# A change to a kernel

A Trainium2 kernel in Tile. Each change is traced through the code before it is run; then its result is given, and at the end why.

## The inputs

From the reference program:

~~~python
D_MODEL = 1024
BATCH = 1
SEQ = 256
DEPTH = 2
CHUNK = 64
N_MIXERS = 2
MIX_WIDTH = D_MODEL // 2
SGU_CHUNK = 128
SGU_HEADS = 4
SGU_HEAD_DIM = MIX_WIDTH // SGU_HEADS
CONV_WIDTH = 3
N_MEM = 256
XA_HEADS = 4
XA_HEAD_DIM = MIX_WIDTH // XA_HEADS
N_EXPERTS = 16
N_GROUPS = 4
GROUP_SIZE = N_EXPERTS // N_GROUPS
TOP_K = 2
D_EXPERT = D_MODEL // 2
N_A = (DEPTH + 1) // 2
N_B = DEPTH // 2
ALPHA = (2 * DEPTH) ** 0.25
BETA = (8 * DEPTH) ** -0.25
LN_EPS = 1e-5
GLA_HEADS = 4
GLA_DK = 64
GLA_DV = 128
GLA_GATE_RANK = 16
GLA_GATE_TEMP = 16.0
GLA_CHUNK = 64
DIFF_HEADS = 4
DIFF_DK = 64
DIFF_DV = 128
N_BUCKETS = 32
MAX_DISTANCE = 128
MLA_HEADS = 16
MLA_Q_LORA = 256
MLA_KV_LORA = 128
MLA_NOPE = 64
MLA_ROPE = 32
MLA_DV = 64
ROPE_THETA = 10000.0
D_FF = 2816
N_EXPERTS_2 = 8
Q_BLOCK = 128
DEEPNORM_ALPHA = (2 * DEPTH) ** 0.25
DEEPNORM_BETA = (8 * DEPTH) ** -0.25
N_EVEN = (DEPTH + 1) // 2
N_ODD = DEPTH // 2
EVEN_IN = sum(EVEN_IN_WIDTHS)
ODD_OUT = MLA_HEADS * MLA_DV
def setup_inputs(seed=0):
    out = dict(first_inputs(seed))
    for name, value in second_inputs(seed + 1).items():
        if name != "x":
            out[name + "_2"] = value
    return out
def setup_inputs(seed=0):
    import zlib
    import numpy as np
    out = dict(_drawn_inputs(seed))
    spreads = {}
    factors = {'sgu_ln_g': 3.819,
     'sgu_b': 3.033,
     'gla_gate_up_2': 2.756,
     'gla_gate_bias_2': 5.897,
     'gla_norm_gain_2': 8.0,
     'diff_norm_gain_2': 8.0,
     'mla_q_norm_gain_2': 8.0,
     'mla_kv_norm_gain_2': 8.0}
    for name, (base, spread) in spreads.items():
        noise = np.random.default_rng([zlib.crc32(name.encode()), seed]).standard_normal(out[name].shape)
        drawn = base * np.exp(spread * noise) if base else spread * noise
        out[name] = jnp.asarray(drawn.astype(out[name].dtype))
    for name, factor in factors.items():
        out[name] = (out[name] * factor).astype(out[name].dtype)
    return out
~~~

## The kernel

This version passes the check below. Parts that the changes do not touch are left out, as marked.

~~~python
from contextlib import ExitStack
import numpy as np
import concourse.bass as bass
import concourse.tile as tile
from concourse import mybir
from concourse._compat import with_exitstack
F32 = mybir.dt.float32
F32R = mybir.dt.float32r
BF = mybir.dt.bfloat16
I32 = mybir.dt.int32
AF = mybir.ActivationFunctionType
OP = mybir.AluOpType
AX = mybir.AxisListType
ET = mybir.EngineType
PSUM = bass.MemoryType.PSUM
DRAM = bass.MemoryType.DRAM
D = 1024
T = 256
ALPHA = 4.0 ** 0.25
E1, F1, CAP1 = 16, 512, 64
E2, F2, CAP2 = 8, 2816, 128
NSL = F2 // 256
N_RAW, N_HL = 12, 6
# ... lines 24 to 32 stand in the diff
    0, 128, 256, 384, 512, 640, 672, 673, 674, 678, 686)
C_N = 687
P_GLA, P_DIFF, P_Q, P_KV, P_CONV, P_LAM, P_N = 0, 1, 2, 4, 5, 17, 21
def half(i, n=128):
    return slice(i * n, i * n + n)
class Stream:
    def __init__(self, k, chunks, ahead=1, limit=None, room=None):
        self.k, self.chunks, self.ahead = k, chunks, ahead
        self.p_raw, self.p_hl, self.small = room or k.p_raw, k.p_hl, room is not None
        self.loaded, self.done, self.pos, self.pool, self.deep = 0, 0, 0, [], 0
        self.raw, self.ready, self.room = [], [], {}
        self.limit = len(chunks) if limit is None else limit
    def load(self, upto, parts=1):
        k = self.k
        while self.loaded < min(upto, len(self.chunks)):
            src, halves, whole = self.chunks[self.loaded]
            if whole == "narrow":
                raw = k.p_c.tile([128, int(1024 * halves)], F32, name="narrow")
            elif whole == "hl":
                raw = self.p_hl.tile([128, int(1024 * halves)], F32, name="whl", tag="whl")
            else:
                raw = self.p_raw.tile([128, int(1024 * halves)], F32, name="raw", tag="raw")
            src = src() if callable(src) else src
            n = int(1024 * halves) // parts
            for i in range(parts):
                k.nc.sync.dma_start(raw[:, half(i, n)], src[:, half(i, n)])
            self.raw.append((raw, halves, whole))
            self.loaded += 1
    def _split(self):
        k, nc = self.k, self.k.nc
        if self.small:
            src, halves, whole = self.chunks[self.done]
        else:
            self.load(self.done + 1)
            raw, halves, whole = self.raw.pop(0)
        room = self.room.pop(self.done, None)
        self.done += 1
        out, raws = [], []
        n = min(1024, int(1024 * halves))
        for h in range(max(1, int(halves))):
            if self.small:
                r = self.p_raw.tile([128, 1024], F32, name="raw", tag="raw")
# ... lines 75 to 77 left out
            raws.append(r)
            if whole:
                out.append((r, None))
                continue
            hl = room[h] if room else self.p_hl.tile([128, 2, 1024], F32R, name="whl", tag="whl")
            hi, lo = hl[:, 0, :n], hl[:, 1, :n]
            nc.scalar.activation(hi, r, AF.Copy)
            on = nc.gpsimd if h >= 2 - (self.pool[self.done - 1] if self.pool else 0) else nc.vector
            on.tensor_tensor(lo, r, hi, op=OP.subtract)
            out.append((hi, lo))
        self.ready.append((out, raws))
# ... lines 89 to 95 stand in the diff
        self.raws = [r[:, half(j, cols)] for r in raws for j in range(r.shape[-1] // cols)]
        for hi, lo in ready:
            for j in range(hi.shape[-1] // cols):
                s = half(j, cols)
                out.append((hi[:, s], lo[:, s] if lo is not None else None))
        return out
    def prepare(self, n):
        while self.done < min(self.pos + n, self.limit):
            self._split()
    def allow(self, limit):
        self.limit = limit
class Banks:
    def __init__(self, k, banks, pool=None, tags=None):
        self.k, self.banks, self.pool, self.tags, self.n = k, banks, pool, tags, 0
    def tile(self, shape, dt, name, tag=None):
        if self.pool is not None and tag not in self.tags:
            return self.pool.tile(shape, dt, name=name, tag=tag)
        self.n += 1
        return self.k.p_ps.tile(shape, dt, name=name, tag=f"b{self.banks[self.n % len(self.banks)]}")
class Begin:
    def __init__(self, k, stream, limit=None):
        self.k, self.stream, self.limit = k, stream, limit
    def allow(self):
        if self.limit is not None:
            self.stream.allow(self.limit)
    def load(self):
        self.allow()
        self.w = [self.stream.get(256, ahead=0)]
    def more(self):
        self.w.append(self.stream.get(256, ahead=0))
    def mul(self, xt, t, which=(0, 1)):
        k = self.k
        if t == 0:
            pool = Banks(k, (2, 3))
            self.ps = [pool.tile([128, 2, 256], F32, name="begin") for i in range(2)]
            for part in range(2):
                for i in which:
                    for b, (wh, wl) in enumerate(self.w[i]):
                        for x, w in (((xt[0], wh), (xt[0], wl)), ((xt[1], wh),))[part]:
                            k.mm(self.ps[i][:, t], x[:, b, half(t)], w, w is wh and part == b == 0, part == 1 and b == 7)
# ... lines 136 to 138 left out
class BeginWhole(Begin):
    def __init__(self, *args, low=False, all=False):
        super().__init__(*args)
        self.low, self.all = low, all
    def last(self, xf):
        if self.low:
            self.low = Banks(self.k, (0, 1)).tile([128, 256], F32, name="low")
# ... lines 146 to 156 left out
    def __init__(self, k, stream, mt, form, dst, limit=None):
# ... lines 158 to 174 left out
class Kern:
    def __init__(self, ctx, tc, a, upto):
        self.ctx, self.tc, self.nc, self.a, self.upto = ctx, tc, tc.nc, a, upto
        nc = self.nc
        def pool(name, bufs, **kw):
            return ctx.enter_context(tc.tile_pool(name=name, bufs=bufs, **kw))
# ... lines 181 to 184 left out
        self.p_xt = pool("xt", 1)
        self.p_s = pool("small", 2)
        self.p_d = pool("dram", 1, space=DRAM)
        self.p_ps = pool("banks", 1, space=PSUM)
# ... lines 189 to 196 left out
        self.ident = c[:, C_ID:C_ID + 128]
# ... lines 198 to 203 left out
        src = a["rb"]
# ... lines 205 to 214 left out
        self.nc.vector.tensor_tensor(lo, src, hi, op=OP.subtract)
    def warm(self, n, src=None):
        src = self.bf if src is None else src
        ps = self.p_ps.tile([128, 256], F32, name="warm", tag="b3")
        for i in range(n):
            self.mm(ps, src[:, 0:128], src, True, True)
    def mm(self, out, lhsT, rhs, start, stop):
        self.nc.tensor.matmul(out, lhsT, rhs, start=start, stop=stop, skip_group_check=True)
    def mm3(self, out, pairs, start=True, stop=True):
        n = len(pairs)
        for i, ((sh, sl), (mh, ml)) in enumerate(pairs):
# ... lines 226 to 231 left out
    def pair(self, out, jobs, start=True, stop=True):
# ... lines 233 to 235 left out
    def quad(self, out, jobs, start=True, stop=True):
# ... lines 237 to 241 left out
        self.nc.scalar.activation(yh, ps, AF.Copy, scale=gate)
        self.nc.vector.scalar_tensor_tensor(yl, ps, gate, yh, op0=OP.mult, op1=OP.subtract)
        return yh, yl
    def rows(self, x, k, s=slice(None)):
        return x[0][:, k, s], None if x[1] is None else x[1][:, k, s]
    def lin_a(self, w, xt, ps, t, order=None):
        self.mm3(ps, [(self.rows(xt, k, half(t)), w[k]) for k in (order or range(len(w)))])
    def lin_b(self, w, xt, ps, nb=2):
# ... lines 250 to 252 left out
    def new_xt(self):
        xh = self.p_xt.tile([128, 8, 256], F32R, name="xh", tag="xh")
        xl = self.p_xt.tile([128, 8, 256], F32R, name="xl", tag="xl")
        return xh, xl
    def xt_room(self, h):
        return self.p_xt.tile([128, 2, 1024], F32R, name=f"room{h}", tag="xh" if h == 0 else "xl")
    def raw_room(self, h):
        return self.p_raw.tile([128, 2, 1024], F32R, name=f"room{h}", tag="raw")
    def load_act(self, src, xt, stream=None):
        raw = self.p_raw.tile([128, 8, 256], F32, name="xraw", tag="raw")
# ... lines 263 to 268 left out
    def load_ln(self, i, gb=None, by=None):
        if gb is None:
            gb = self.p_raw.tile([128, 2, D], F32, name="lngb", tag="raw")
            gb = gb[:, 0], gb[:, 1]
        src = self.a["lnp"]
        for j in range(2):
            (by or self.nc.sync).dma_start(gb[j], bass.AP(tensor=src.tensor, offset=src.offset + (2 * i + j) * D, ap=[[0, 128], [1, D]]))
        return gb
    def newton(self, rs, v, g, y, t):
# ... lines 278 to 280 left out
        one = v.shape[-1] == 1
# ... lines 282 to 300 left out
        for step in self.newton(out, v, g, y, t):
# ... lines 302 to 318 left out
        held = {}
# ... lines 320 to 343 left out
    def out_proj(self, stream, cat, x, pp, ln, room, begin, order=None, free=False):
        nc = self.nc
        gb = None if free else self.load_ln(ln)
        pre = self.p_x.tile([128, 2, D], F32, name="pre", tag="x")
# ... lines 348 to 358 left out
        if free:
            gb = self.load_ln(ln, [self.p_c.tile([128, D], F32, name="lngb", tag=t) for t in ("lng", "lnb")], nc.scalar)
# ... lines 361 to 366 left out
        def norm(t, *more):
            rs, ms[t] = self.ln_rs(st[:, t])
            self.weave(rs, [lambda: None] + [lambda q=q: first(t, q // 2) if q % 2 == 0 else None for q in range(8)], *more)
# ... lines 370 to 384 left out
    def ln_banks(self, pre, src, gb, pp, begin=None, add=None):
# ... lines 386 to 402 left out
        one = lambda t: [lambda: None] + [lambda q=q: first(t, q // 2) if q % 2 == 0 else None for q in range(8)]
# ... lines 404 to 427 left out
        nc.vector.tensor_reduce(nm, src, axis=AX.X, op=OP.max, negate=True)
# ... lines 429 to 440 left out
        ps = pp.tile([128, 2, 256], F32, name="sc", tag="at")
# ... lines 442 to 457 left out
        ps = {}
# ... lines 459 to 481 left out
    def proj(self, stream, xt, pp, form, dst, j, func=AF.Copy):
        ps = pp.tile([128, 2, 256], F32, name="zps", tag="mm")
# ... lines 484 to 507 left out
        src = a["sgu_gb"]
# ... lines 509 to 614 left out
    def logits(self, stream, xt, pool, pp, n, tag, between=None):
        ps = pp.tile([128, 256], F32, name="rps", tag="mm")
        self.narrow(stream, [x.bitcast(F32) for x in xt], ps, 4)
        self.order(False)
        if between is not None:
# ... lines 620 to 622 left out
        ps = pp.tile([128, 2, n], F32, name="rpt", tag="mm")
# ... lines 624 to 642 left out
    def positions(self, pool, pp, mask, n):
# ... lines 644 to 646 left out
        ps = pp.tile([128, 3, n], F32, name="posps", tag="mm")
        st, on = self.bf[:, 0:128], self.bf[:, 128:256]
# ... lines 649 to 653 left out
        pm = pool.tile([128, 2, n], F32, name="pm")
        nc.vector.scalar_tensor_tensor(pm, ps[:, 0:2, :], 1.0, mask, op0=OP.add, op1=OP.mult)
        nc.vector.tensor_scalar(pm, pm, -1.0, None, op0=OP.add)
        cnt = pool.tile([128, n], F32, name="cnt")
        nc.vector.tensor_copy(cnt, ps[:, 2, :])
        return pm, cnt
    def most(self, pool, cnt):
        big = pool.tile([128, 1], F32, name="big")
        self.nc.vector.tensor_reduce(big, cnt, axis=AX.X, op=OP.max)
        bigi = pool.tile([128, 1], I32, name="bigi")
        self.nc.vector.tensor_copy(bigi, big)
        return bigi
    def token_split(self, x):
        h = self.p_xt.tile([128, 2, D], F32R, name="xth", tag="xh")
        lo = self.p_xt.tile([128, 2, D], F32R, name="xtl", tag="xl")
        for q in range(2):
            for t in range(2):
# ... lines 671 to 677 stand in the diff
            for t in range(2):
# ... lines 679 to 689 stand in the diff
        nc.vector.scalar_tensor_tensor(scr, ps[:, 1, :], 1.0, sT.bitcast(F32), op0=OP.mult, op1=OP.mult, accum_out=gs)
        return sT, gs
    def route1(self, pool, pp, ps):
        nc = self.nc
        sh = [128, 2, 4, 4]
        flat = lambda t: t.rearrange("p t g e -> p t (g e)")
        sc = pool.tile(sh, F32, name="sc")
        self.sigmoid = nc.scalar.activation(flat(sc), ps, AF.Sigmoid)
        sel = pool.tile(sh, F32, name="sel")
        nc.vector.tensor_tensor(flat(sel), flat(sc), self.rbb[:, None, :].to_broadcast([128, 2, E1]), op=OP.add)
        m1, o1 = self.first_max(pool, sel, C_DESC4, sh, "a")
        nc.vector.scalar_tensor_tensor(sel, o1, -1e30, sel, op0=OP.mult, op1=OP.add)
        m2, o2 = self.first_max(pool, sel, C_DESC4, sh, "b")
        nc.vector.tensor_tensor(m1, m1, m2, op=OP.add)
        _, og = self.first_max(pool, m1, C_DESC4, [128, 2, 4], "g")
# ... lines 705 to 707 left out
        cb = pool.tile([128, 2, E1], F32, name="cb")
        nc.vector.tensor_tensor(cb, flat(sc), mask, op=OP.mult)
        s = pool.tile([128, 2], F32, name="gsum")
        nc.vector.tensor_reduce(s, cb, axis=AX.X, op=OP.add)
        nc.vector.reciprocal(s, s)
        nc.vector.tensor_tensor(cb, cb, s[:, :, None].to_broadcast([128, 2, E1]), op=OP.mult)
        pm, cnt = self.positions(pool, pp, mask, E1)
        return cb, pm, cnt
    def turned_hidden(self, h, hh, hl, g, u, pg, tag, after=None):
        nc = self.nc
        with ExitStack() as st:
            if after is not None:
                st.enter_context(self.tc.issue_after(after.ins))
            nc.scalar.activation(h, g, AF.Silu)
        nc.vector.tensor_tensor(h, h, u, op=OP.mult)
        ps = pg.tile([128, 2, 256], F32, name="tb", tag=tag)
        for j in range(2):
            for t in range(2):
                nc.tensor.transpose(ps[:, j, half(t)], h[:, t, half(j)], self.ident)
        self.split(hh, hl, ps)
    def dense1(self, stream, xt, wt, e, halves, acc, pool, pg, py, began=None):
        nc = self.nc
        whole = xt[1] is None
        for f in halves:
# ... lines 732 to 734 left out
            if began is not None:
                began.mul(xt, 1, (1,))
                self.turned_hidden(h, hh, hl, *began.ps, pg, "rg", self.sigmoid)
            else:
                g = []
                for i in range(2):
                    ps = pg.tile([128, 2, 256], F32, name="rg", tag="rg")
                    self.lin_b(stream.get(256), xt, ps)
# ... lines 743 to 756 left out
    def moe1(self, layer, stream, x, xt, fill, began, begin):
        nc, tc = self.nc, self.tc
        pre = self.p_x.tile([128, 2, D], F32, name="pre", tag="x")
        part = lambda e: e == 0 and fill is None
        with ExitStack() as st:
            pool = st.enter_context(tc.tile_pool(name=f"moe{layer}", bufs=1))
            with ExitStack() as st2:
# ... lines 764 to 767 left out
                cb, pm, cnt = self.route1(pool, pp, lg)
# ... lines 769 to 774 left out
                else:
                    dp = st2.enter_context(tc.tile_pool(name=f"d{layer}", bufs=1))
                    pg = st2.enter_context(tc.tile_pool(name=f"dg{layer}", bufs=4, space=PSUM))
# ... lines 778 to 782 left out
            bank = lambda t, c: ya[t][c]
            with ExitStack() as st2:
                w2 = st2.enter_context(tc.tile_pool(name=f"moew{layer}", bufs=2))
                pg, pp = Banks(self, (0, 1)), Banks(self, (2, 3))
                xe, slots, hs, ys = {}, {}, {}, {}
                lo, up = half(0, 64), half(1, 64)
                def gather(es):
                    n = 4
                    S = w2.tile([128, 2, 4, CAP1], F32R, name="S", tag="S", bufs=1)
                    for t in range(2):
                        nc.vector.tensor_tensor(S[:, t, :n], self.iota[:, None, :CAP1].to_broadcast([128, n, CAP1]),
                                                pm[:, t, es[0]:es[0] + n, None].to_broadcast([128, n, CAP1]), op=OP.is_equal)
                    xs = w2.tile([128, 8, 4, CAP1], F32, name="xe", tag="xe", bufs=1)
                    for i, e in enumerate(es):
                        xe[e] = xs[:, :, i]
                    for k in range(8):
                        ps = pp.tile([128, 4, CAP1], F32, name="gps", tag="mm")
                        for i, src in enumerate((xth, xtl)):
                            for t in range(2):
                                self.mm(ps[:, :n], src[:, t, half(k)], S[:, t, :n], i == t == 0, i == t == 1)
                        if k % 2:
                            nc.vector.tensor_copy(xs[:, k, :n], ps[:, :n])
                        else:
                            nc.scalar.activation(xs[:, k, :n], ps[:, :n], AF.Copy)
# ... lines 807 to 822 left out
                def hidden(e, h):
# ... lines 824 to 832 left out
                def down(e):
# ... lines 834 to 839 left out
                    ys[e] = self.slot_out([self.p_c.tile([128, 512], F32R, name="sy", tag=t) for t in ("lng", "lnb")], ps, slots[e][1])
                def scatter(e):
                    for t in range(2):
                        for c in range(2):
                            if e == 0:
                                self.mm(ya[t][c], self.ident, pre[:, t, half(c, 512)], True, False)
                        for i in range(2):
                            for c in range(2):
                                r = half(c, 64)
                                self.mm(ya[t][c], slots[e][0][r, half(t)], ys[e][i][r, :], False, e == E1 - 1 and i == 1)
                    del slots[e], ys[e]
                for e in range(E1 + 1):
# ... lines 852 to 861 left out
                    if e == E1:
                        begin.load()
                        gb = self.load_ln(2 * layer + 1)
# ... lines 865 to 869 left out
    def turned(self, x, pg, tag, whole=False):
# ... lines 871 to 883 left out
        self.nc.vector.tensor_scalar(w, pm, float(cap), None, op0=OP.is_ge)
        self.nc.vector.tensor_tensor(w, w, cb, op=OP.mult)
        return w
    def rest1(self, layer, bank, x, cb, pm, bigi, part):
        nc, tc = self.nc, self.tc
        rv = nc.values_load(bigi[0:1, 0:1], engines=BRANCH, min_val=0, max_val=T)
        with tc.If(rv > CAP1):
            with ExitStack() as st:
                p1 = st.enter_context(tc.tile_pool(name=f"rest{layer}", bufs=1))
                pg, py = Banks(self, (0, 1)), Banks(self, (2, 3))
                room = st.enter_context(tc.tile_pool(name=f"rr{layer}", bufs=2))
# ... lines 895 to 915 left out
        ps = pp.tile([128, 512], F32, name="bps", tag="mm")
        nc.tensor.matmul(ps, rb, self.oh, start=True, stop=True)
# ... lines 918 to 931 left out
    def spread(self, ps, rs, i):
        for t in range(2):
            self.nc.tensor.transpose(ps[:, half(t)], rs[:, i, t:t + 1].to_broadcast([128, 128]), self.ident)
    def even(self, stream, x, xt, began, begin, pool, pp):
# ... lines 936 to 950 left out
        two = [self.p_raw.tile([128, 2, 1024], F32, name=f"room{i}", tag="raw") for i in range(2)]
# ... lines 952 to 968 left out
        def gates():
            ps, tmp = [], [w(), w()]
            for d in range(2):
                ps.append(pp.tile([128, 2, 256], F32, name="glps", tag="at"))
# ... lines 973 to 1010 left out
        def states(b):
            kv = {}
            ps = [pp.tile([128, 3, 128], F32, name="kvps", tag="at") for par in range(2)]
            jobs = [[(d, ck) for d in range(2) for ck in orders[d] if ck % 2 == par] for par in range(2)]
# ... lines 1015 to 1030 left out
        at = {}
        def gla_attn(b):
# ... lines 1033 to 1038 left out
            for h in range(2):
                at[2 * b + h] = pool.tile([128, 2, 2, 128], F32, name="attn", tag="w", bufs=self.nw)
                nc.vector.tensor_tensor(at[2 * b + h], ps[h], msk[:, :, None, :].to_broadcast([128, 2, 2, 128]), op=OP.mult)
        def gla_out(b):
            ps = [pp.tile([128, 256], F32, name="ogps", tag="at") for h in range(2)]
            for t in range(2):
# ... lines 1045 to 1047 left out
                jobs = [(d, ck, ck - 1 if d == 0 else 2 - ck) for d in range(2) for ck in (2 * t, 2 * t + 1)]
                jobs = [j for j in jobs if j[2] >= 0]
# ... lines 1050 to 1146 left out
    def gate_up(self, stream, xt, pool, pg, began=None):
# ... lines 1148 to 1151 left out
            h = pool.tile([128, 2, 256], F32, name="fh", tag="fh")
# ... lines 1153 to 1158 left out
            ps = pg.tile([128, 2, 256], F32, name="fgu", tag="fgu")
# ... lines 1160 to 1163 left out
        h = pool.tile([128, 2, 256], F32, name="fh", tag="fh")
        hh = pool.tile([128, 2, 256], F32R, name="fhh", tag="fhh")
        hl = pool.tile([128, 2, 256], F32R, name="fhl", tag="fhl")
# ... lines 1167 to 1176 left out
    def swiglu(self, stream, xt, pool, pg, ya, began=None, n=NSL):
# ... lines 1178 to 1184 left out
    def four(self, pool):
        return [[pool.tile([128, 512], F32, name=f"fy{t}{h}") for h in range(2)] for t in range(2)]
    def ffn(self, stream, x, xt, began, begin, ln):
        nc, tc = self.nc, self.tc
        pre = self.p_x.tile([128, 2, D], F32, name="pre", tag="x")
        with ExitStack() as st:
            pool = st.enter_context(tc.tile_pool(name="ffn", bufs=2))
            py = st.enter_context(tc.tile_pool(name="ffny", bufs=1, space=PSUM))
# ... lines 1193 to 1195 left out
            gb = self.load_ln(ln)
# ... lines 1197 to 1200 left out
    def odd(self, stream, x, xt, began, begin, pool, pp):
# ... lines 1202 to 1204 left out
        hl = pool.tile([128, 2, 3, 256], F32R, name="room0")
# ... lines 1206 to 1214 left out
        def norm(dst, src, n):
            sums = self.p_s.tile([128, 2], F32, name="rmss")
            sq = pool.tile([128, 2, 256], F32, name="sq", tag="w", bufs=self.nw)
            for t in range(2):
                nc.scalar.activation(sq[:, t, :n], src[:, t], AF.Square, accum_out=sums[:, t:t + 1])
            rs = self.p_s.tile([128, 2], F32, name="rmr2")
            self.rsqrt(rs, sums, 1.0 / n, 1e-6)
            for t in range(2):
                nc.scalar.activation(dst[:, t], src[:, t], AF.Copy, scale=rs[:, t:t + 1])
# ... lines 1224 to 1236 left out
        ps = turn(krt)
# ... lines 1238 to 1299 left out
        return self.out_proj(stream, catT, x, pp, 6, room, begin, free=True)
    def route2(self, pool, w2, pp, ps):
# ... lines 1302 to 1310 left out
        pm, cnt = self.positions(pool, pp, both, E2)
# ... lines 1312 to 1315 left out
        gt = w2.tile(sq, F32, name="gt", tag="sel", bufs=1)
# ... lines 1317 to 1322 left out
        idx = pool.tile([128, n], F32, name="idx")
        nc.vector.tensor_reduce(idx, gt, axis=AX.X, op=OP.add)
        idxi = pool.tile([128, n], I32, name="idxi")
        nc.vector.tensor_copy(idxi, idx)
# ... lines 1327 to 1334 left out
        cb = pool.tile(sh, F32, name="cb")
        nc.vector.tensor_tensor(cb, o1, w1.to_broadcast(sh), op=OP.mult)
        nc.vector.tensor_tensor(lg, o2, ex.to_broadcast(sh), op=OP.mult)
        nc.vector.tensor_tensor(cb, cb, lg, op=OP.add)
        out = [cb, pm]
        sh = [128, 2, n, n]
        tmp = w2.tile(sh, F32, name="permt", tag="sT", bufs=1)
        for name, src, less in (("pms", pm, float(CAP2)), ("cbs", cb, 0.0)):
# ... lines 1343 to 1347 left out
            out.append(o)
        full = pool.tile([128, E2], F32, name="cap")
        nc.vector.memset(full[:, 0:1], float(CAP2 + CAP3))
        cap = full[:, 1:]
        nc.vector.tensor_scalar(cap, rank, float(HEAVY) - 0.5, float(CAP2 - CAP1), op0=OP.is_lt, op1=OP.mult)
        mid = pool.tile([128, n], F32, name="mid")
        nc.vector.tensor_scalar(mid, rank, float(SMALL) - 0.5, float(CAP1 - CAP3), op0=OP.is_lt, op1=OP.mult)
        nc.vector.scalar_tensor_tensor(cap, mid, float(CAP3), cap, op0=OP.add, op1=OP.add)
        over = pool.tile([128, E2], F32, name="over")
        nc.vector.tensor_tensor(over, cnt, full, op=OP.subtract)
        nc.vector.tensor_scalar(over, over, 0.0, None, op0=OP.max)
        return (*out, full, self.most(pool, over))
    def index2(self, r):
        idx, regs = self.ranked
        if r not in regs:
# ... lines 1363 to 1376 stand in the diff
            out += [("up", *j)] if j else []
            out += [("down", *turned)] if turned else []
            turned = None
            if last is not None:
                if isinstance(last[0], int):
                    turned = last
                out.append(("hid" if turned else "down", *last))
            out += [("more", *j)] if j else []
            last = j
        return out
    def chunks2(self, jobs):
        w = self.a["w_moe2"]
        def chunk(r, j):
            if r is None or r == FIRST:
# ... lines 1391 to 1393 left out
            return (lambda: w[bass.ds(self.index2(r), 1), j].rearrange("o p f -> (o p) f")), 2, r >= HEAVY
        c = []
        for step, r, s in self.steps2(jobs):
            if step == "up":
                c += [chunk(r, 2 * s), chunk(r, 2 * s + 1)]
            elif step == "down":
                c.append(chunk(r, 2 * NSL + s))
        return c
    def moe2(self, stream, x, xt, began, ln, out):
        nc, tc = self.nc, self.tc
        pre = self.p_x.tile([128, 2, D], F32, name="pre", tag="x")
        with ExitStack() as st:
            pool = st.enter_context(tc.tile_pool(name="m2", bufs=1))
            w2 = st.enter_context(tc.tile_pool(name="m2w", bufs=2))
            p0 = st.enter_context(tc.tile_pool(name="m2y0", bufs=1, space=PSUM))
            pg, early = Banks(self, (0, 1)), Banks(self, (0, 1))
            lg = self.logits(stream, xt, w2, early, E2, "fh")
            cb, pm, pms, cbs, cap, over = self.route2(pool, w2, early, lg)
            for t in range(2):
                nc.gpsimd.tensor_scalar(pre[:, t], x[:, t], ALPHA, None, op0=OP.mult)
            y0 = self.four(p0)
# ... lines 1415 to 1422 stand in the diff
                    return self.gate_up(stream, xt, w2, pg, began if s == 0 else None)
                ps = pg.tile([128, 2, 256], F32, name="sgu", tag="fgu")
                h = w2.tile([128, 2, 256], F32, name="sh", tag="fh")
                h, t = h[:, 0], h[:, 1, 0:128]
                if r < HEAVY:
                    raws = []
                    for i in range(2):
                        w = stream.get(256)
                        raws.append(stream.raws)
                        self.mm3(ps[:, i, :], [((xe[r][:, k, 0], xe[r][:, k, 1]), w[k]) for k in range(8)])
# ... lines 1433 to 1439 stand in the diff
                        return h, t
                    return h
                ps = ps[:, 0]
                w = enumerate(zip(stream.get(256), stream.get(256)))
                if r < SMALL:
                    self.pair(ps, [(xe[r][:, k], g[0], u[0]) for k, (g, u) in w])
                else:
                    ps, h = ps[:, 0:128], h[:, 0:128]
                    self.quad(ps, [(xe[r][:, k], *(v[0][:, half(j)] for v in (g, u) for j in range(2))) for k, (g, u) in w])
                nc.scalar.activation(h[hi], ps[lo], AF.Silu)
                nc.vector.tensor_tensor(h[hi], h[hi], ps[hi], op=OP.mult)
                return h
            def hid(r, s, h):
                if r < HEAVY:
                    ps = pg.tile([128, 320], F32, name="shT", tag="fgu")
                    tail = None
                    if r == FIRST:
                        h, t = h
                        tail = w2.tile([128, 2, CAP3], F32, name="thT", tag="thT")
                        nc.tensor.transpose(ps[:, 256:], t[hi], self.ident[hi, hi])
                        nc.scalar.activation(tail.rearrange("p j n -> p (j n)"), ps[:, 256:], AF.Copy)
                    for j in range(2):
                        nc.tensor.transpose(ps[:, half(j)], h[:, half(j)], self.ident)
                    ps = ps[:, 0:256].rearrange("p (j n) -> p j n", j=2)
                    hh = w2.tile([128, 2, 128], F32R, name="shh", tag="fhh")
                    hl = w2.tile([128, 2, 128], F32R, name="shl", tag="fhl")
# ... lines 1466 to 1468 left out
                ps = pg.tile([128, 2, n], F32, name="lT", tag="fgu")
                if r < SMALL:
                    for j in range(2):
                        nc.tensor.transpose(ps[:, j, :], h[hi, half(j)], self.ident[hi, hi])
                else:
                    nc.tensor.transpose(ps.rearrange("p j n -> p (j n)"), h[hi], self.ident[hi, hi])
                hT = w2.tile([128, 2, n], F32, name="lhT", tag="fhh")
                nc.scalar.activation(hT, ps, AF.Copy)
                return hT
            def down(r, s, h):
                w = stream.get(1024)
                if r is None:
                    self.dense_down(w, h, y0, s == 0, s == DENSE2 - 1)
                    if s == DENSE2 - 1:
                        for t in range(2):
                            for c in range(2):
                                v = pre[:, t, half(c, 512)]
                                nc.vector.scalar_tensor_tensor(v, y0[t][c], cb[:, t, 0:1], v, op0=OP.mult, op1=OP.add)
                    return
                start, stop = s == (DENSE2 if r == FIRST else 0), s == NSL - 1
# ... lines 1489 to 1499 stand in the diff
                cs = [half(c, 512) for c in range(2)]
                if r < HEAVY:
                    for c in range(2):
                        self.mm3(ys[r][c], [((h[0][:, k, :], h[1][:, k, :]), (w[k][0][:, cs[c]], w[k][1][:, cs[c]])) for k in range(2)],
                                 start=start, stop=stop)
                    if r == FIRST:
                        x = h[2]
                        quarters(ys[TAIL][:, 0:256])
                elif r < SMALL:
                    self.pair(ys[r][0], [(h[:, k], w[k][0][:, cs[0]], w[k][0][:, cs[1]]) for k in range(2)], start, stop)
                else:
                    quarters(ys[r][0][:, 0:256])
                if not stop:
                    return
# ... lines 1514 to 1530 stand in the diff
            def select(r):
                n = size(r)
                if r in small:
                    m = len(small) + 1
                    sel[r] = w2.tile([128, 2, m, n], F32, name="sel", tag="sel", bufs=1)
                    for t in range(2):
                        nc.vector.tensor_tensor(sel[r][:, t], self.iota[:, None, :n].to_broadcast([128, m, n]),
                                                pms[:, t, SMALL + 1:, None].to_broadcast([128, m, n]), op=OP.is_equal)
                    sel[r] = sel[r].rearrange("p t m n -> p t (m n)")
                    t = w2.tile([128, 8, m * n], F32, name="xq", tag="xq", bufs=1)
                    for e in (*small, TAIL):
                        xe[e] = t[:, :, half(e - SMALL, n)]
                    xe["small"] = t
                    return
# ... lines 1545 to 1556 stand in the diff
                for k in range(m):
                    for t in range(2):
                        self.mm(ps[:, k], x[:, t, half(m * q + k)], sel[r][:, t], t == 0, t == 1)
                v = xe["small" if r in small else r][:, half(q, m)]
                if r < HEAVY:
                    self.split(v[:, :, 0], v[:, :, 1], ps)
                else:
                    nc.scalar.activation(v, ps, AF.Copy)
# ... lines 1565 to 1571 stand in the diff
            def scatter(r, t, c):
                ps = pg.tile([128, 512], F32, name="scps", tag="fgu")
                for i in range(2):
# ... lines 1575 to 1638 stand in the diff
            wt = p1.tile([128, 2, E2], F32, name="left", bufs=1)
            for t in range(2):
                nc.vector.tensor_tensor(wt[:, t], pm[:, t], cap, op=OP.is_ge)
# ... lines 1642 to 1648 stand in the diff
                self.swiglu(Stream(self, self.chunks2([(lambda e=e: e, s) for s in todo])), xt, p1, pg, bank, n=len(todo))
                for t in range(2):
                    for c in range(2):
                        v = pre[:, t, half(c, 512)]
                        nc.vector.scalar_tensor_tensor(v, bank[t][c], wt[:, t, e:e + 1], v, op0=OP.mult, op1=OP.add)
            for t in range(2):
                for c in range(2):
                    nc.scalar.activation(bank[t][c], pre[:, t, half(c, 512)], AF.Copy)
    def ln_out(self, pre, bank, gb, out):
        nc = self.nc
        self.order(True)
# ... lines 1660 to 1662 left out
        for t in range(2):
            for c in range(2):
                nc.vector.bn_stats(st[:, t, c, :], bank[t][c])
            a, b = self.ln_rs(st[:, t])
            steps.append(a)
            ms.append(b)
        piece = lambda t, c: pre[:, t, half(c, 512)]
        def centre():
            nc.vector.tensor_scalar(nm, ms[1][0], -1.0, None, op0=OP.mult)
            for c in range(2):
                v = piece(1, c)
                nc.scalar.activation(v, bank[1][c], AF.Identity, bias=nm)
                nc.gpsimd.tensor_tensor(v, v, gb[0][:, half(c, 512)], op=OP.mult)
        def first(c):
            nc.vector.scalar_tensor_tensor(piece(0, c), bank[0][c], ms[0][0], gb[0][:, half(c, 512)], op0=OP.subtract, op1=OP.mult)
        none = lambda: None
        self.weave(steps[1][:1] + [centre] + steps[1][1:], steps[0], [none, none, none, lambda: first(0), none, none, lambda: first(1)])
        for t, c in ((0, 0), (1, 1), (0, 1), (1, 0)):
            v, b = piece(t, c), gb[1][:, half(c, 512)]
# ... lines 1682 to 1689 left out
    def run(self, out):
        nc, tc, a = self.nc, self.tc, self.a
        wd, wh = a["w_dense"], a["w_half"]
        pos = [0, 0]
        narrow = [[(a["w_narrow"][i], 0.25, "narrow")] for i in range(4)]
        def full(n, whole=False):
            pos[0] += n
            return [(wd[i], 2, whole) for i in range(pos[0] - n, pos[0])]
        def small():
            pos[1] += 1
            return [(wh[pos[1] - 1], 1, False)]
# ... lines 1701 to 1708 left out
        def spread(c):
            turn = ["raw"] * N_RAW + ["hl"] * N_HL
            n = len(turn)
            return [(src, halves, turn[i % n] if i < len(c) - N_HL else "raw") for i, (src, halves, whole) in enumerate(c)]
        chunks = full(16) + narrow[0] + full(2) + spread(pipe1(0, False))
# ... lines 1714 to 1754 left out
            mt = tuple(self.p_raw.tile([128, 8, 256], F32R, name=nm, tag="raw") for nm in ("memh", "meml"))
# ... lines 1756 to 1805 left out
    same = j // 64 == i // 64
# ... lines 1807 to 1864 left out
    half = []
# ... lines 1866 to 1911 left out
~~~

## The check

Each version is built for the chip and then run in the instruction-level simulator with its race detector on. The run must end, and the outputs must be finite and agree with the reference within bounds. A version can fail by a data race, a semaphore race, a deadlock, NaN or inf, wrong values, a read of memory that it has not written, or a refusal by the build. The simulator fills memory that was never written with NaN and refuses most reads of bytes that still belong to an earlier tile. Tile gives a tile its slot at its first write; tiles of one tag take their slots in the order in which the code first writes them, while other ready work may be reordered; a deadlock over slots is found when the kernel is built.

## Change 1, to the kernel above

~~~diff
--- before.py
+++ after.py
@@ -24,9 +24,8 @@
 WARM0, WARM = 30, 24
 POOL = tuple(map(int, "0021001000012221112220221210"))
 LAG = 2
-DENSE2, HEAVY, SMALL, CAP3 = 3, 3, 4, 32
+DENSE2, HEAVY, SMALL, CAP3 = 2, 3, 4, 32
 FIRST, TAIL = -1, 7
-SEQ2, AMONG2 = (4, 0, 5, 1, 6, 2, 3), (3, 0, 3, 0, 2, 0, 0)
 RSQ = (1024 / 27) ** 2
 BRANCH = [ET.PE, ET.DVE, ET.Activation, ET.SP]
 C_ID, C_FT, C_BT, C_IOTA, C_ONES, C_SUM4, C_CIDX, C_PIDX, C_DESC4, C_DESC8, C_QIDX = (
@@ -89,7 +88,7 @@
     def get(self, cols, ahead=None):
         self.pos += 1
         self.prepare(self.ahead if ahead is None else ahead)
-        while sum(not c[2] for c in self.chunks[self.pos:self.done]) < self.deep and self.done < min(self.pos + 6, self.limit):
+        while sum(not c[2] for c in self.chunks[self.pos:self.done]) < self.deep and self.done < min(self.pos + 4, self.limit):
             self._split()
         out = []
         ready, raws = self.ready.pop(0)
@@ -671,7 +670,7 @@
                 s = half(q, 512)
                 self.split(h[:, t, s], lo[:, t, s], x[:, t, s])
         return h, lo
-    def slot_rows(self, pool, pp, pm, cb, e, idx, tag="mm", scr="h", bufs=2):
+    def slot_rows(self, pool, pp, pm, cb, e, idx, tag="mm", scr="h", bufs=2, sl="sT"):
         nc = self.nc
         ps = pp.tile([128, 2, 256], F32, name="slps", tag=tag)
         for i, m in enumerate((pm, cb)):
@@ -679,11 +678,11 @@
                 if isinstance(e, int):
                     src = m[:, t, e:e + 1].to_broadcast([128, 128])
                 else:
-                    src = pool.tile([128, 4, 32], F32, name="slsp", tag="slsp", bufs=1)
+                    src = pool.tile([128, 4, 32], F32, name="slsp", tag="sel", bufs=1)
                     nc.vector.tensor_copy(src, m[:, t, e, None].to_broadcast([128, 4, 32]))
                     src = src.rearrange("p a b -> p (a b)")
                 nc.tensor.transpose(ps[:, i, half(t)], src, self.ident)
-        sT = pool.tile([128, 256], F32R, name="sT", tag="sT", bufs=bufs)
+        sT = pool.tile([128, 256], F32R, name="sT", tag=sl, bufs=bufs)
         nc.vector.tensor_scalar(sT, ps[:, 0, :], idx, None, op0=OP.is_equal)
         scr = pool.tile([128, 256], F32, name="slscr", tag=scr, bufs=2)
         gs = pool.tile([128, 1], F32, name="gs", tag="gs")
@@ -1363,14 +1362,12 @@
             regs[r] = self.nc.values_load(idx[0:1, r:r + 1], engines=[ET.SP], min_val=1, max_val=E2 - 1)
         return regs[r]
     def jobs2(self):
-        out = [(None, s) for s in range(DENSE2)]
-        for r, n in zip(SEQ2, AMONG2):
-            at = [(2 * i + 1) * NSL // (2 * n) for i in range(n)]
-            for s in range(NSL):
-                for _ in range(at.count(s)):
-                    out.append((FIRST, DENSE2 + sum(d == FIRST for d, _ in out)))
-                out.append((r, s))
-        return out
+        one = lambda r, i=0, n=NSL: [(r, s) for s in range(i, n)]
+        def turns(a, b):
+            return [j for i in range(max(len(a), len(b))) for j in a[i:i + 1] + b[i:i + 1]]
+        z, h, l = one(FIRST, DENSE2), one(2), one(3)
+        return (one(None, 0, DENSE2) + z[:2] + turns(one(4), z[2:]) + turns(one(0), one(5)) + turns(one(1), one(6))
+                + h[:3] + turns(h[3:], l[:8]) + l[8:])
     def steps2(self, jobs):
         out, turned, last = [], None, None
         for j in [*jobs, None, None]:
@@ -1415,8 +1412,9 @@
             xe, sel, slots, ys, sums = {}, {}, {}, {}, {}
             size = lambda r: CAP2 if r < HEAVY else CAP1 if r < SMALL else CAP3
             small = range(SMALL, E2 - 1)
-            last = SEQ2[-1]
-            before, after = dict(zip(SEQ2[1:], SEQ2)), dict(zip(SEQ2, SEQ2[1:]))
+            jobs = self.jobs2()
+            last = jobs[-1][0]
+            begins, ends = {r: i for i, (r, _) in reversed([*enumerate(jobs)])}, {r: i for i, (r, _) in enumerate(jobs)}
             lo, hi = half(0, 64), half(1, 64)
             def up(r, s):
                 if r is None:
@@ -1433,7 +1431,7 @@
                     nc.scalar.activation(h, ps[:, 0, :], AF.Silu)
                     nc.vector.tensor_tensor(h, h, ps[:, 1, :], op=OP.mult)
                     if r == FIRST:
-                        ps = p0.tile([128, 128], F32, name="tgu", tag="fy11")
+                        ps = self.p_ps.tile([128, 128], F32, name="tgu", tag="b3")
                         self.quad(ps, [(xe[TAIL][:, k], *(v[:, half(j)] for v in w for j in range(2))) for k, w in enumerate(zip(*raws))])
                         nc.scalar.activation(t[hi], ps[lo], AF.Silu)
                         nc.vector.tensor_tensor(t[hi], t[hi], ps[hi], op=OP.mult)
@@ -1489,11 +1487,15 @@
                 if start and r == FIRST:
                     ys[r] = [p0.tile([128, 512], F32, name=f"zy{c}", tag=f"fy0{c}") for c in range(2)]
                     ys[TAIL] = p0.tile([128, 512], F32, name="ty", tag="fy10")
+                elif start and r < HEAVY or start and r == small[0]:
+                    ys[r] = [self.p_ps.tile([128, 512], F32, name=f"sy{c}", tag=f"b{2 + c}") for c in range(2 if r < HEAVY else 1)]
                 elif start:
-                    ys[r] = [self.p_ps.tile([128, 512], F32, name=f"sy{c}", tag=f"b{2 + c}") for c in range(2 if r < HEAVY else 1)]
+                    ys[r] = [p0.tile([128, 512], F32, name="sy", tag="fy11")]
                 def quarters(y):
                     self.quad(y, [(x[:, k], *(stream.raws[k][:, half(j, 256)] for j in range(4))) for k in range(2)], start, stop)
                 def collect(q, y):
+                    if "small" not in ys:
+                        ys["small"] = w2.tile([128, 1024], F32, name="yq", bufs=1)
                     for j in range(4):
                         nc.scalar.activation(ys["small"][half(q, 32), half(j, 256)], y[half(j, 32)], AF.Copy)
                 x = h
@@ -1514,17 +1516,9 @@
                 if r == FIRST:
                     collect(3, ys[TAIL][:, 0:256])
                 if r in small:
-                    if r == small[0]:
-                        ys["small"] = w2.tile([128, 1024], F32, name="yq", bufs=1)
                     collect(r - SMALL, ys[r][0][:, 0:256])
-                    if r != small[-1]:
-                        return
-                    r = "small"
-                    src = [ys[r][:, half(c, 512)] for c in range(2)]
                 else:
-                    src = ys[r]
-                if r != FIRST:
-                    gated(r, src)
+                    gated(r, ys[r])
             def gated(r, src):
                 room = [self.p_c.tile([128, 2, 512], F32R, name="sy", tag=t) for t in ("lng", "lnb")]
                 ys[r] = [self.slot_out([y[:, c] for y in room], v, slots[r][1]) for c, v in enumerate(src)]
@@ -1545,12 +1539,12 @@
                 sel[r] = w2.tile([128, 2, n], F32, name="sel", tag="sel", bufs=1)
                 for t in range(2):
                     nc.vector.tensor_scalar(sel[r][:, t], self.iota[:, :n], pms[:, t, r + 1:r + 2], None, op0=OP.is_equal)
-                if r == FIRST:
+                if r in (FIRST, 1):
                     xe[r] = w2.tile([128, 8, 2, CAP2], F32R, name="xe", tag="xe", bufs=1)
                 elif r < HEAVY:
                     xe[r] = self.p_xt.tile([128, 8, 2, CAP2], F32R, name="xe", tag="xh")
                 else:
-                    xe[r] = w2.tile([128, 8, CAP1], F32, name="xl", tag="xq", bufs=1)
+                    xe[r] = self.p_xt.tile([128, 8, CAP1], F32, name="xl", tag="xl")
             def gather(r, q):
                 n, m = sel[r].shape[-1], 4 if r < HEAVY or r in small else 8
                 ps = pg.tile([128, m, n], F32, name="gps", tag="fgu")
@@ -1565,7 +1559,7 @@
             def rows(r):
                 idx = C_PIDX if r == "small" or r < HEAVY else C_CIDX
                 e, idx = (slice(SMALL + 1, TAIL + 2), C_QIDX) if r == "small" else (r + 1, idx)
-                slots[r] = self.slot_rows(w2, pg, pms, cbs, e, self.c[:, idx:idx + 1], "fgu", "fh", 1)
+                slots[r] = self.slot_rows(w2, pg, pms, cbs, e, self.c[:, idx:idx + 1], "fgu", "fh", 1, "sTl" if r == last else "sT")
             def spread(r, i, t, c, ps, start):
                 rows, y = (slice(0, 128), ys[r][c]) if r == "small" or r < HEAVY else (half(c, 64), ys[r][0])
                 self.mm(ps, slots[r][0][rows, half(t)], y[i][rows, :], start, i == 1)
@@ -1575,64 +1569,67 @@
                     spread(r, i, t, c, ps, i == 0)
                 v = pre[:, t, half(c, 512)]
                 nc.vector.tensor_tensor(v, v, ps, op=OP.add)
-            def more(r, s):
-                b = before.get(r)
-                b = "small" if b == small[-1] else None if b in small else b
-                if b is not None and 2 <= s < 6:
-                    scatter(b, (s - 2) // 2, (s - 2) % 2)
-                n = after.get(r)
-                if n is not None and n not in small:
-                    if s == 5:
-                        select(n)
-                    if s in (7, 8) and (n < HEAVY or s == 7):
-                        gather(n, s - 7)
-                if r is None and s > 0:
-                    r = (FIRST, small[0])[s - 1]
-                    select(r)
-                    for q in range(2):
-                        gather(r, q)
-                    return
-                if r == after[small[-1]]:
-                    if s == 6:
-                        rows(FIRST)
-                        gated(FIRST, ys[FIRST])
-                    if s in (8, 9):
-                        for c in range(2):
-                            scatter(FIRST, s - 8, c)
-                    if s == NSL - 1:
-                        rows(r)
-                elif s == 6 and r not in (None, FIRST, *small[:-1]):
-                    rows("small" if r in small else r)
-                if r == last and s == 8:
-                    bank.extend(self.four(p0))
+            gb, bank, hidden, work = [], [[None, None], [None, None]], {}, {}
+            def at(i, fn, *args):
+                work.setdefault(i, []).append((fn, args))
+            def norm():
+                v = w2.tile([128, 2, D], F32, name="lngb", tag="xe", bufs=1)
+                gb.extend(self.load_ln(ln, (v[:, 0], v[:, 1]), nc.scalar))
+            def total(t, c, tile):
+                bank[t][c] = tile()
+                self.mm(bank[t][c], self.ident, pre[:, t, half(c, 512)], True, False)
+            def shared():
+                ps = pg.tile([128, 512], F32, name="fy11")
+                pg.banks = (pg.banks[(pg.n + 1) % 2],)
+                return ps
+            def spreads(r):
+                for i in range(2):
                     for t in range(2):
                         for c in range(2):
-                            self.mm(bank[t][c], self.ident, pre[:, t, half(c, 512)], True, False)
-            gb, bank, hidden = [], [], {}
-            for step, r, s in self.steps2(self.jobs2()):
+                            spread(r, i, t, c, bank[t][c], False)
+            halves = [(t, c) for t in range(2) for c in range(2)]
+            for r, i in ((FIRST, DENSE2 - 1), (small[0], DENSE2 - 1), *((r, begins[r] - 3) for r in range(SMALL))):
+                at(i - (0 <= r < SMALL), select, r)
+                for q in range(1 if HEAVY <= r < SMALL else 2):
+                    at(i + q * (0 <= r < SMALL), gather, r, q)
+            for r in (FIRST, 0, 1):
+                at(ends[r] - 1, rows, r)
+                for q in range(4):
+                    at(ends[r] + 3 + q, scatter, r, *halves[q])
+            i = ends[1] + 7
+            at(i, rows, "small")
+            at(i, lambda: gated("small", [ys["small"][:, half(c, 512)] for c in range(2)]))
+            for q in range(4):
+                at(i + 1 + q, scatter, "small", *halves[q])
+            assert i + 5 < ends[2] < ends[last] - 2
+            at(ends[2] - 1, rows, 2)
+            at(ends[last] - 4, rows, last)
+            at(ends[last] - 9, norm)
+            for (t, c), tag in zip(halves, ("fy00", "fy01", "fy10")):
+                at(ends[2] + 1, total, t, c, lambda tag=tag: p0.tile([128, 512], F32, name=tag, tag=tag))
+            at(ends[last], total, 1, 1, shared)
+            at(ends[last], spreads, 2)
+            done = 0
+            for step, r, s in self.steps2(jobs):
                 if step == "up":
-                    if r == SEQ2[0] and s == 0:
+                    if done == DENSE2:
                         fixed = tc.manual_schedule(engines={ET.PE, ET.DVE, ET.Activation})
                         fixed.__enter__()
                         stream.deep = 2
-                    if r == last and s == 2:
-                        v = w2.tile([128, 2, D], F32, name="lngb", tag="xe", bufs=1)
-                        gb = self.load_ln(ln, (v[:, 0], v[:, 1]), nc.scalar)
                     hidden[r, s] = up(r, s)
                 elif step == "hid":
                     hidden[r, s] = hid(r, s, hidden[r, s])
                 elif step == "down":
                     down(r, s, hidden.pop((r, s)))
                 else:
-                    more(r, s)
-            for i in range(2):
-                for t in range(2):
-                    for c in range(2):
-                        spread(last, i, t, c, bank[t][c], False)
+                    for fn, args in work.get(done, ()):
+                        fn(*args)
+                    done += 1
+            spreads(last)
             fixed.__exit__(None, None, None)
-            self.rest2(pre, bank, x, cb, pm, cap, over, w2)
+            self.rest2(pre, bank, x, cb, pm, cap, over, w2, Banks(self, (*pg.banks, 2, 3)))
             self.ln_out(pre, bank, gb, out)
-    def rest2(self, pre, bank, x, cb, pm, cap, over, p1):
+    def rest2(self, pre, bank, x, cb, pm, cap, over, p1, pg):
         nc, tc = self.nc, self.tc
         rv = nc.values_load(over[0:1, 0:1], engines=BRANCH, min_val=0, max_val=T)
         with tc.If(rv > 0):
@@ -1642,7 +1639,6 @@
                 nc.vector.tensor_tensor(wt[:, t], wt[:, t], cb[:, t], op=OP.mult)
                 for c in range(2):
                     nc.scalar.activation(pre[:, t, half(c, 512)], bank[t][c], AF.Copy)
-            pg = Banks(self, (0, 1, 2, 3))
             xt = self.turned(x, pg, "fgu")
             for e in range(E2):
                 todo = range(0 if e else DENSE2, NSL)
~~~

### Trace

1. Hunks, in order.
 - Constants: `DENSE2` goes 3→2; `SEQ2` and `AMONG2` go.
 - `get`: look-ahead falls from `pos + 6` to `pos + 4` (tags `raw`, `whl`).
 - `slot_rows`: `slsp` moves to tag `sel`; new parameter `sl` names the tag of `sT`.
 - `jobs2`: new interleaving. `moe2` builds `begins` and `ends`.
 - `up`: `tgu` moves from `fy11` to `b3`.
 - `down`: `sy` of 3, 5 and 6 moves to `fy11`; `yq` is created in `collect`; `gated` is called for FIRST there.
 - `select`: `xe[1]` goes to `xe`, `xe[3]` to p_xt `xl`.
 - `rows`: tag `sTl` for the last rank.
 - `more` is replaced by a `work` table; the final bank (1,1) comes from `shared()`.
 - `rest2` receives its three banks.

2. Job indices, with NSL = 11. Dense is 0–1 and FIRST s=2,3 is 2–3. Rank 4 is at 4,6..16 and then 18–21; FIRST s=4..10 is at 5,7..17. Rank 0 is 22..42 even, rank 5 is 23..43 odd. Rank 1 is 44..64, rank 6 is 45..65. Rank 2 is 66–68 and then 69..83 odd; rank 3 is 70..84 even and then 85–87. The total is 88. The old list had 3+8+77 = 88, so the job and chunk counts are equal, and a `stream.pool` of the old length still covers them.

3. `steps2` emits for job i: up i, down i-2, hid i-1, more i. `done` rises only at a "more", so it equals i throughout. `done == DENSE2` is met only at up 2, so `fixed` is entered once. The last "more" is 87; down 86, hid 87 and down 87 follow it.

4. The work table. At 1: select and gather of FIRST, then of 4. `at(i - (0 <= r < SMALL), select, r)` gives selects at 18, 40, 62, 66; gathers are at 19/20, 41/42, 63/64 and 67. Rows are at 16, 41, 63, 71 (small), 82 and 83. Scatters are at 20–23, 45–48, 67–70 and 72–75. `norm` is at 78, three totals at 84, the fourth with `spreads(2)` at 87. The assertion reads 76 < 83 < 85 and holds.

5. Is each `xe` written before use? `xe[TAIL]` is set by select(4) at 1, and up(FIRST,2) reads it at 2. Rank 0 is gathered at 19/20 for 22, rank 1 at 41/42 for 44, rank 2 at 63/64 for 66, rank 3 at 67 for 70. For rank 3, m = 8, so one gather fills all eight blocks. Every operand precedes its reader.

6. Do the tags turn over in time? Tag `xe`: FIRST is last read at up 17, rank 1 is written at 41 and last read at 64, `lngb` arrives at 78. Tag `xh`: the dense `xt` ends at up 1, rank 0 runs 19–42, rank 2 starts at 63. Tag `xl`: the low half of `xt` ends with dense and rank 3 starts at 67; its 2 KiB fits an 8 KiB slot. No later first write stands ahead of an earlier reader.

7. Tag `sel`, one slot: FIRST and then small at 1, rank 0 written at 18 and read to 20, rank 1 at 40–42, rank 2 at 62–64, rank 3 at 66–67. Only "small" has a non-integer `e`, so `slsp` enters at 71, after the gather at 67. Its four copies are each transposed before the next copy in code order.

8. Tag `sT`: FIRST 16–23, rank 0 41–48, rank 1 63–70, small 71–75, rank 2 82–87. Rank 3 is written at 83 while rank 2's is live, and `sTl` separates them. `gs` has two slots from w2's bufs=2, and exactly ranks 2 and 3 overlap there. SBUF growth is 1 KiB for `sTl` less 0.5 KiB for `slsp`; the total cannot be formed.

9. PSUM b2/b3. `began` tiles are consumed at up 0. `tgu` takes b3 at steps 2–17, and rank 4 takes only b2 from down step 6 to 23. Rank 0 takes b2 and b3 at 24, gated at 44; rank 1 at 46, gated at 66; rank 2 at 68, gated at 85. Does `tgu` meet an accumulator in b3? The first one is at 24, after up 17, so no.

10. PSUM p0. Dense `y0` is read at step 2, in down(None,1). FIRST takes `fy00`, `fy01`, `fy10` at 4 with `start` at s = 2, and finishes at 19. `fy11` serves rank 5 at 25–45, rank 6 at 47–67, rank 3 at 72–89. Totals reuse the first three at 84.

11. `shared()` at 87. Up 87 takes one bank of (0,1) and hid 86 the other, so the new tile gets up 87's bank, already drained by Silu and the multiply. After the increment, `pg.banks[(pg.n + 1) % 2]` is the other bank. Hid 87 uses that one alone, and nothing later in `pg` touches the total.

12. Does accumulation survive two groups of spreads? `total` starts each bank once, and both spreads pass start False. The `stop` from rank 2's second half precedes rank 3's matmuls. The Trainium skill's PSUM page states that last_mm behaves as a plain accumulate, so rank 3 adds on. Each total owns a 2 KiB bank, so no other start clears its bits.

13. `yq`: quarter 3 at step 19 creates it, quarter 0 at 23, quarter 1 at 45, quarter 2 at 67. All 128 partitions exist before `gated("small")` at 71, whose rows come first in the same list. Gated outputs in `lng`/`lnb`: written at 19, 44, 66, 71, 85, 89; last reads at 23, 48, 70, 75, 87. Each write follows the previous read in code order.

14. Is any contribution lost? Dense is added to `pre` at step 2; FIRST, 0, 1 and small are scattered by 75; `pre` enters the totals at 84 and 87; ranks 2 and 3 are spread directly. All are present once. `rest2` begins expert 0 at `DENSE2`, matching the new split.

15. Could `whl` lock up under the fixed order? At each `get`, the current split chunk holds two tiles and at most two chunks ahead hold four, six in all, equal to N_HL. A further split waits only for matmuls emitted earlier. The `fh` scratch adds one tile after hid i-1 has read its own, leaving h_i as the other live one.

16. `rest2` runs on the free `pg` bank plus 2 and 3, excluding the bank that holds (1,1). The dense path runs `gate_up` on two banks, so three suffice for it. The bodies of `turned` and `swiglu` are left out, as are the parts of `run` that build this stream; they decide nothing visible here.

17. Weighing. The riskiest new access is bank (1,1) in a scratch bank while hid 87 and `rest2` still need scratch. It is closed by `pg.banks = (pg.banks[(pg.n + 1) % 2],)` with `Banks(self, (*pg.banks, 2, 3))`. No fault was found in the printed lines; the remaining risk is SBUF space and unseen stream set-up. The forecast is a pass.

Verdict before the run: it passes the check (chance of passing: 77 in 100).

### Result

The version passed the check. It also gave the right result on a Trainium2 chip.

## Why change 1 passed

A near version deadlocked:

~~~text
DeadlockException: Deadlock detected!
Tile rT_22758 (needed by I-22759, InstMatmult from kernel.py::876) is waiting for a slot of tag 'b0' of pool 'banks' (bufs=1); all of that tag's slots are held by fy11_22676.
Tile whl_22897 (needed by I-22898, InstActivation from kernel.py::83) is waiting for a slot of tag 'whl' (without tag= or offset=, a tile's tag is its name) of pool 'hl' (bufs=6); all of that tag's slots are held by whl_22768, whl_22771, whl_22776, whl_22779, whl_22833, whl_22836.
[cut]
~~~

From that version to this one (the hunks that bear on the fault; 5 others are left out):

~~~diff
--- before.py
+++ after.py
@@ -1631,7 +1628,7 @@
             spreads(last)
             fixed.__exit__(None, None, None)
-            self.rest2(pre, bank, x, cb, pm, cap, over, w2)
+            self.rest2(pre, bank, x, cb, pm, cap, over, w2, Banks(self, (*pg.banks, 2, 3)))
             self.ln_out(pre, bank, gb, out)
-    def rest2(self, pre, bank, x, cb, pm, cap, over, p1):
+    def rest2(self, pre, bank, x, cb, pm, cap, over, p1, pg):
         nc, tc = self.nc, self.tc
         rv = nc.values_load(over[0:1, 0:1], engines=BRANCH, min_val=0, max_val=T)
@@ -1643,5 +1640,4 @@
                 for c in range(2):
                     nc.scalar.activation(pre[:, t, half(c, 512)], bank[t][c], AF.Copy)
-            pg = Banks(self, (0, 1, 2, 3))
             xt = self.turned(x, pg, "fgu")
             for e in range(E2):
~~~

The riskiest point is output bank (1,1). Rank 3's accumulator holds `fy11` in `p0` until the last down, so `shared()` takes a scratch bank, b0 or b1, for the final total. That tile stays live through `rest2`, which copies `bank[t][c]` out and back, and into `ln_out`, which reads `bank[1][1]`.

Two lines keep it right. `pg.banks = (pg.banks[(pg.n + 1) % 2],)` confines later `pg` tiles to the other bank. `Banks(self, (*pg.banks, 2, 3))` hands `rest2` only that bank and b2, b3.

The near version still built `pg = Banks(self, (0, 1, 2, 3))` inside `rest2`. Its message shows `rT_22758`, which an `InstMatmult` needs (probably a transpose in `turned`, whose body is left out), waiting for b0, which is held by `fy11_22676`, the name `shared()` gives its tile. The tile's release follows its reads in `ln_out`, which come after the wait: a cycle. The rule is that each b tag has one slot (message, `bufs=1`) and that a slot is freed only after all accessors of its tile (Tile's release rule). The `whl_22897` line is likely a consequence: stalled `rest2` matmuls leave its split weights unreleased.

The trace in hindsight. The forecast was right. Steps 11 and 16 decided it: they followed the total into a scratch bank and found that `rest2` excludes that bank. One step is loose: step 3's "emits for job i: up i, down i-2, hid i-1" is false for the two dense jobs, which have no hid and whose downs come at 1 and 2; step 10 places `down(None,1)` at 2 correctly. The other job counts and work-table positions recount as stated. Steps 8 and 16 leave the SBUF total and the bodies of `turned` and `swiglu` to unprinted lines; the pass settles that the build accepts both.

To carry over. When an accumulator is moved into a bank that was scratch, list every later user of that scratch set, helper functions that build their own set included, and check that none asks for the bank before the accumulator's last read.
